# A change to a kernel

A Trainium2 kernel in raw Bass. Each change is traced through the code before it is run; then its result is given, and at the end why.

## The inputs

From the reference program:

~~~python
D_MODEL = 1024
BATCH = 1
SEQ = 512
DEPTH = 2
N_MEM = 256
HEAD_DIM = 64
ROPE_DIM = HEAD_DIM // 4
ROPE_THETA = 500000.0
RMS_EPS = 1e-6
N_TOK_HEADS = 12
N_MEM_HEADS = 4
MIX_WIDTH = (N_TOK_HEADS + N_MEM_HEADS) * HEAD_DIM
MEM_Q = N_MEM_HEADS * HEAD_DIM
D_FF = ((8 * D_MODEL // 3 + 255) // 256) * 256
Q_BLOCK = 128
DSA_KV_RANK = 128
DSA_NOPE = HEAD_DIM - ROPE_DIM
IDX_HEADS = 8
IDX_DIM = 64
DSA_TOPK_MAX = 256
DSA_COLS = [N_TOK_HEADS * HEAD_DIM, DSA_KV_RANK, ROPE_DIM,
            IDX_HEADS * IDX_DIM, IDX_DIM, IDX_HEADS, MEM_Q]
NSA_GROUPS = 2
NSA_HPG = N_TOK_HEADS // NSA_GROUPS
CMP_LEN = 32
CMP_STRIDE = 16
CMP_HIDDEN = 128
SLC_LEN = 64
SLC_TOP_MAX = 16
WIN = 512
NSA_Q_BLOCK = 64
FORCE_SCORE = 1e9
NSA_KV = NSA_GROUPS * HEAD_DIM
NSA_COLS = [N_TOK_HEADS * HEAD_DIM, NSA_KV, NSA_KV, NSA_KV, NSA_KV, NSA_KV, NSA_KV,
            N_TOK_HEADS * 3, MEM_Q]
N_A = (DEPTH + 1) // 2
N_B = DEPTH // 2
N_MIXERS = 2
N_GLA_LAYERS = (DEPTH + 1) // 2
def setup_inputs(seed=0):
    out = dict(first_inputs(seed))
    for name, value in second_inputs(seed + 1).items():
        if name != "x":
            out[name + "_2"] = value
    return out
def setup_inputs(seed=0):
    import zlib
    import numpy as np
    out = dict(_drawn_inputs(seed))
    spreads = {}
    factors = {'mem_norm': 8.0,
     'dsa_ckv_norm': 4.453,
     'nsa_cmp_pos_k': 64.0,
     'gla_b_gate_up_2': 8.0,
     'swa_sinks_2': 8.0,
     'ffn_norm': 3.913,
     'nsa_cmp_pos_v': 5.606,
     'nsa_cmp_k_w1': 4.038,
     'nsa_cmp_k_w2': 3.84}
    for name, (base, spread) in spreads.items():
        noise = np.random.default_rng([zlib.crc32(name.encode()), seed]).standard_normal(out[name].shape)
        drawn = base * np.exp(spread * noise) if base else spread * noise
        out[name] = __import__('jax').numpy.asarray(drawn.astype(out[name].dtype))
    for name, factor in factors.items():
        out[name] = (out[name] * factor).astype(out[name].dtype)
    return out
~~~

## The kernel

This version passes the check below. Parts that the changes do not touch are left out, as marked.

~~~python
from contextlib import ExitStack
import numpy as np
import concourse.bass as bass
from concourse import mybir
F32 = mybir.dt.float32
F32R = mybir.dt.float32r
BF16 = mybir.dt.bfloat16
I32 = mybir.dt.int32
ALU = mybir.AluOpType
ACT = mybir.ActivationFunctionType
AX = mybir.AxisListType
P = 128
# ... lines 13 to 27 left out
EPS = 1e-6
# ... lines 29 to 145 left out
def program(nc, A):
    with ExitStack() as ctx:
# ... lines 148 to 278 left out
        eps = sb("eps", [P, 1])
# ... lines 280 to 286 left out
        nmax = sb("nmax", [P, 9])
# ... lines 288 to 323 left out
        consts_made = sem("consts_made")
# ... lines 325 to 427 left out
        def _(pool):
# ... lines 429 to 511 left out
            for qt, after in ((1, "mk1.0"), (2, "mv1"), (3, "q0.0")):
                rests(start, CHUNK[after] + AHEAD)
                start = CHUNK[after] + AHEAD
                if qt == 1:
                    pool.wait_ge(consts_made, 2)
# ... lines 517 to 533 left out
        def _(pe):
# ... lines 535 to 775 left out
            pe.sem_inc(transposed, 2)
            pe.sem_inc(pv_done, 2)
            pe.wait_ge(consts_made, 1)
# ... lines 779 to 794 left out
            pe.wait_ge(consts_made, 2)
# ... lines 796 to 998 left out
                if l == 1:
                    column_tile("sk", norm="mixpre1")
                    column_tile("sv")
                    sum_late("mixpre1")
                    inverse_late("mixpre1")
                    column_tile("sq0")
                    to_tokens("sv", diag)
                    for j in range(1, KT):
                        column_tile(f"sq{j}")
                    wait_evacuated(pe, "svT")
                    pe.wait_ge(k_split, 13)
                    def banks_free():
                        for j in (KT - 2, KT - 1):
                            wait_evacuated(pe, f"sq{j}")
                    attention_stream(pe, STREAMS[2], lambda at: attention_begin(at, banks_free), pair_of_heads)
                    concat("scat", "swa1", UNIT0["swa1"] + 32)
                for j in range(KT):
                    column_tile(f"mix{l}.{j}", (h_hi, h_lo) if l else (gla_hi, gla_lo), cat=None if j else "scat" if l else "gla")
                sum_squares(f"mixpost{l}")
                for half in range(2):
                    up(f"mup{l}{half}", HALF_FT, f"mlppre{l}")
                    if half:
                        sum_squares(f"mlppre{l}")
                    down(f"mdown{l}{half}", mact_hi, mact_lo, HALF_FT, 2, 2, 2 * FT + HALF_FT * (2 * l + half))
                sum_squares(f"mlppost{l}")
        @block.scalar
        def _(act):
            following = [0]
            def split(t, per=0, i=0):
                act.wait_ge(raw_loaded[t % RAW], 16 * (t // RAW + 1) + 16 * per // RAW * i)
                if per or t >= RING:
                    act.wait_ge(chunks_used, t - RING + 1 + per * i)
                nc.scalar.activation(w_hi[:, t % RING, :], w_raw[:, t % RAW, :], ACT.Copy).then_inc(hi_ready, 1)
            def split_ahead(t):
                while following[0] <= min(t + AHEAD, N_CHUNKS - 1):
                    split(following[0])
                    following[0] += 1
            def product(name, c=None):
                n = dict(JOBS)[name]
                if n:
                    split_ahead(CHUNK[name] + n - 1)
                wait_product(act, name)
            def move(name, out, src=None, func=ACT.Copy, **how):
                product(name)
                nc.scalar.activation(out, of(name)[:, 0:SEQ] if src is None else src, func, **how).then_inc(evacuated[JOB[name] % 2], 1)
            def square(k, name, src, n=SEQ, ready=None, later=0):
                b = 9 * SUMS.index(name)
                if b or k >= 2:
                    act.wait_ge(sq_added, b + k if k >= 2 else b)
                nc.scalar.activation(sq[:, k % 2, 0:n], src, ACT.Square).then_inc(sq_done, 1)
            def deviation(job, n=SEQ, scale=1.0):
                if job[4:] in ROOTED:
                    wait_evacuated(act, job)
                    nc.scalar.activation(root[:, :], inv_root[:, :], ACT.Sqrt).then_inc(root_ready, 1)
                    return
                product(job)
                nc.scalar.activation(root[:, 0:n // P], of(job)[:, 0:n // P], ACT.Sqrt, scale=scale, bias=eps[:, 0:1]).then_inc(evacuated[JOB[job] % 2], 1)
            def round_gained(name, added):
                for k in range(KT):
                    act.wait_ge(x_added[k % 2], added + k // 2 + 1)
# ... lines 1059 to 1064 stand in the diff
            def index_logits(qt):
                n_ = (qt + 1) * P
                def relu(h):
                    n = (qt - 1) * IDX_HEADS + h
                    act.wait_ge(idx_ready, n + 1)
                    if n >= 2:
                        act.wait_ge(idx_weighed, n - 1)
                    nc.scalar.activation(relu_l[:, n % 2, 0:n_], index_bank(n)[:, 0:n_], ACT.Relu).then_inc(idx_relu, 1)
                relu(0)
                for h in range(IDX_HEADS):
                    if h + 1 < IDX_HEADS:
                        relu(h + 1)
                    n = (qt - 1) * IDX_HEADS + h
                    act.wait_ge(idx_relu, n + 1)
                    if n >= 2:
                        act.wait_ge(idx_added, n - 1)
                    nc.scalar.activation(weighed[n % 2][:, 0:n_], relu_l[:, n % 2, 0:n_], ACT.Identity,
                                         scale=widx[:, qt, h:h + 1]).then_inc(idx_weighed, 1)
            def round_queries(kind, j, tile):
                for part, hi, _ in both_heads(kind, j, tile):
                    nc.scalar.activation(hi, part, ACT.Copy).then_inc(q_rounded, 1)
            def round_keys(raw, hi):
                for part, _, to, _ in both_groups(raw, hi):
                    nc.scalar.activation(to, part, ACT.Copy).then_inc(k_rounded, 1)
            def exponentials(kind, pair, u, i):
                _, qt, br = attention_unit(kind, u)
                per = PER_PAIR[kind]
                g, s4 = UNIT0[kind] + pair * per + u, slot_of(kind, u)
                act.wait_ge(max_ready, g + 1 + per * i)
                act.wait_ge(transposed, g + 1 + per * i)
                if compressed(kind, u):
                    nc.scalar.activation(prob[:, g % 2, 0:P], c_shift[:, :, :].rearrange("p a c -> p (a c)"), ACT.Exp).then_inc(probs_ready, 1)
                    return
                n = P * len(key_tiles(kind, qt, br))
                nc.scalar.activation(prob[:, g % 2, 0:n], score_bank[bank_of(kind, u)][:, 0:n], ACT.Exp, bias=nmax[:, s4:s4 + 1],
                                     accum_out=psum_p[:, s4:s4 + 1]).then_inc(probs_ready, 1)
                if kind.startswith("swa") and u % TT == TT - 1:
                    four = slice(s4 - TT + 1, s4 + 1)
                    act.wait_ge(sink_shifted, heads_before(kind, u) + 1 + 2 * i)
                    nc.scalar.activation(sinkexp[:, four], sink_shift[:, four], ACT.Exp).then_inc(sink_ready, 1)
            def move_transposed(kind, pair, u, i):
                _, qt, br = attention_unit(kind, u)
                per = PER_PAIR[kind]
                g, n = UNIT0[kind] + pair * per + u, P if compressed(kind, u) else P * len(key_tiles(kind, qt, br))
                act.wait_ge(transposed, g + 3 + per * i)
                act.wait_ge(pv_done, g + 1 + per * i)
                nc.scalar.activation(probT[:, g % 2, 0:n], probT_bank[g % 2][:, 0:n], ACT.Copy).then_inc(probT_ready[g % 2], 1)
            def attention_begin(at):
                for u in range(3):
                    exponentials(*at(u))
                for u in range(2):
                    if not moved_by_vector(at(u)[0], u):
                        move_transposed(*at(u))
            def pair_of_heads(per, at):
                for u in range(per):
                    if at(u + 3):
                        exponentials(*at(u + 3))
                    if at(u + 2) and not moved_by_vector(at(u + 2)[0], at(u + 2)[2]):
                        move_transposed(*at(u + 2))
            def concat(prefix, n):
                hi, _ = concat_of(n)
                for j in range(KT):
                    name = f"{prefix}.{j}"
                    product(name)
                    nc.scalar.activation(hi[:, j, :], of(name)[:, :], ACT.Copy).then_inc(cat_rounded, 1)
            def loop(t0, steps, per, body):
                split_ahead(t0 - 1)
                over = t0 + per * steps + AHEAD > N_CHUNKS
                with act.Fori(0, steps - over) as i:
                    body(i, lambda u: split(t0 + u + AHEAD, per, i))
                following[0] = t0 + per * (steps - over) + AHEAD
                if over:
                    last = steps - 1
                    body(last, lambda u: split_ahead(t0 + per * last + u))
            def up_gated(l):
                t0 = CHUNK[f"up{l}.0"]
                def body(i, ahead):
                    for f in range(2):
                        c = FT * l + f
                        ahead(2 * f)
                        act.wait_ge(gate_normed, c + 1 + 2 * i)
                        nc.scalar.activation(sq[:, f, :], sq[:, f, :], ACT.Silu).then_inc(silu_done, 1)
                        ahead(2 * f + 1)
                        act.wait_ge(act_made, c + 1 + 2 * i)
                        nc.scalar.activation(act_hi[:, bass.ds(2 * i + f, 1), :].rearrange("p a n -> p (a n)"), tmp[:, f, :], ACT.Copy).then_inc(act_rounded, 1)
                loop(t0, FT // 2, 4, body)
            def up_relu(l, half):
                t0, n0 = CHUNK[f"mup{l}{half}.0"], JOB[f"mup{l}{half}.0"]
                c0 = 2 * FT + HALF_FT * (2 * l + half)
                def body(i, ahead):
                    for f in range(4):
                        ahead(f)
                        act.wait_ge(chunks_used, t0 + f + 1 + 4 * i)
                        act.wait_ge(act_made, c0 + f - 1 + 4 * i)
                        nc.scalar.activation(sq[:, f % 2, :], bank[(n0 + f) % 2][:, :], ACT.Relu).then_inc(relu_done, 1)
                        act.wait_ge(act_made, c0 + f + 1 + 4 * i)
                        nc.scalar.activation(mact_hi[:, bass.ds(4 * i + f, 1), :].rearrange("p a n -> p (a n)"), tmp[:, f % 2, :], ACT.Copy).then_inc(act_rounded, 1)
                loop(t0, HALF_FT // 4, 4, body)
            def down(prefix, per_tile, step, name, src):
                t0, n0 = CHUNK[f"{prefix}.0"], JOB[f"{prefix}.0"]
                def body(i, ahead):
                    for j in range(step):
                        for c in range(per_tile):
                            ahead(j * per_tile + c)
                        act.wait_ge(evacuated[(n0 + j) % 2], (n0 + j) // 2 + 1 + step // 2 * i)
                        act.wait_ge(sq_added, 9 * SUMS.index(name) + j + step * i)
                        tile = src[:, bass.ds(step * i + j, 1), :].rearrange("p a n -> p (a n)")
                        if name in ("attn1", "final"):
                            scale = gains_at(name, j + step * i) if name == "attn1" else both_gains[:, bass.ds(j + step * i, 1)]
                            nc.scalar.activation(h_hi[:, bass.ds(step * i + j, 1), :].rearrange("p a n -> p (a n)"), tile, ACT.Identity,
                                                 scale=scale).then_inc(gain_rounded, 1)
                        nc.scalar.activation(sq[:, j % 2, :], tile, ACT.Square).then_inc(sq_done, 1)
                        if name == "final":
                            act.wait_ge(gained_sq_added, j + 1 + step * i)
                            nc.scalar.activation(tmp[:, j % 2, :], tile, ACT.Square,
                                                 scale=cols[:, bass.ds(GAINS.index("final") * KT + j + step * i, 1)]).then_inc(gained_sq_done, 1)
# ... lines 1181 to 1191 stand in the diff
                nc.scalar.activation(h_hi[:, k, :], x[:, k, :], ACT.Identity, scale=col("attn0", k)).then_inc(gain_rounded, 1)
                square(k, "attn0", x[:, k, :])
                if k in (2, 5):
                    split_ahead((2, 5).index(k) - AHEAD)
            split_ahead(-1)
            def memory_hi(l):
                for k in range(KT):
                    nc.scalar.activation(mem_hi[l][:, k, :], memx[:, k, :], ACT.Identity, scale=col(f"mem{l}", k)).then_inc(mem_rounded, 1)
            def memory_keys(l, j):
                move(f"mk{l}.{j}", k_mem[:, l, j, :], of(f"mk{l}.{j}")[:, 0:N_MEM])
            def memory_values(l):
                name = f"mv{l}"
                product(name)
                act.wait_ge(diag_ready, INVERSES.index("meminv") + 1)
                for n in range(2):
                    r = nc.scalar.activation(v_mem[:, l, n, :], of(name)[:, n * 2 * P:(n + 1) * 2 * P], ACT.Identity, scale=rstd_mcol[:, n:n + 1])
                r.then_inc(evacuated[JOB[name] % 2], 1)
            move("kx", kx[:, :])
            root_late("attn0")
            act.wait_ge(mem_in, 16)
            for k in range(KT):
                square(k, "mem", memx[:, k, :], N_MEM)
            move("qidx0", qidx[:, 0, :])
            memory_hi(0)
            move("qidx1", qidx[:, 1, :])
            move("qidx2", qidx[:, 2, :])
            deviation("memsum", N_MEM)
            act.wait_ge(roped, 1)
            nc.scalar.activation(kidx2[HD:P, :], kx[0:HD, :], ACT.Copy).then_inc(kidx_copied, 1)
            memory_hi(1)
            move("qidx3", qidx[:, 3, :])
            move("widxT", widx[:, :, :], of("widxT")[:, :].rearrange("p (a n) -> p a n", a=TT)[:, :, 96:96 + IDX_HEADS],
                 scale=IDX_HEADS ** -0.5 * IDX_DIM ** -0.5)
            for j in range(2):
                memory_keys(0, j)
            product("ckv")
            nc.scalar.activation(ckv[:, :], of("ckv")[:, :], ACT.Copy).then_inc(act_step, 1)
            nc.scalar.activation(sq[:, 0, :], of("ckv")[:, :], ACT.Square).then_inc(evacuated[JOB["ckv"] % 2], 1)
            memory_values(0)
            act.wait_ge(ckv_mean, 1)
            nc.scalar.activation(root[:, :], inv_root[:, :], ACT.Sqrt).then_inc(root_ready, 1)
            wait_evacuated(act, "widxT")
            index_logits(1)
            for j in range(2):
                memory_keys(1, j)
            index_logits(2)
            move("dsa_k", dsa_k[:, :])
            wait_evacuated(act, "dsa_k")
            for o in (0, HD):
                nc.scalar.activation(dsa_k[o:o + ROPE, :], kx[HD:HD + ROPE, :], ACT.Copy).then_inc(act_step, 1)
            move("dsa_v", dsa_v[:, :, :], of("dsa_v")[:, 0:TT * HD].rearrange("p (a n) -> p a n", a=TT))
            memory_values(1)
            act.wait_ge(act_step, 3)
            nc.scalar.activation(k_dsa[0][:, :], dsa_k[:, :], ACT.Copy).then_inc(k_rounded, 1)
            index_logits(3)
            def round_rotated0(j):
                act.wait_ge(roped, 6 + j)
                round_queries("dsa", j, q0[:, j, :])
            for j in range(6):
                move(f"q0.{j}", q0[:, j, :], scale=SCALE)
            for j in range(3):
                round_rotated0(j)
            move("qmem0.0", qmem0[:, 0, :], scale=SCALE)
# ... lines 1255 to 1260 stand in the diff
                    wait_product(act, f"down0.{KT - 1}")
                    for c in range(2):
                        act.dma_start(cmp_w1[c][:, :, :], A["cmp_w1"][c]).then_inc(cmp_in, 16)
                        act.dma_start(cmp_pos[c][:, :, :], A["cmp_pos"][c]).then_inc(cmp_in, 16)
                    act.dma_start(cmp_w2k[:, :], A["cmp_w2k"]).then_inc(cmp_in, 16)
# ... lines 1266 to 1271 stand in the diff
                        act.wait_ge(roped, 14 + j)
                        round_queries("nsa0", j, q1r[:, j % 2, :])
                    move("kw", k_raw[:, 1, :])
                    move("q1.0", q1[:, 0, :], scale=SCALE)
                    move("q1.1", q1[:, 1, :], scale=SCALE)
                    act.wait_ge(roped, 12)
                    round_keys(k_raw[:, 0, :], k_nsa[0][:, 0:2, :])
                    move("cmp_hk", cmp_hk[:, :], of("cmp_hk")[:, 0:2 * N_CMP], ACT.Gelu_apprx_tanh)
                    move("q1.2", q1[:, 2, :], scale=SCALE)
                    act.wait_ge(roped, 13)
                    round_keys(k_raw[:, 1, :], k_nsa[0][:, 2:4, :])
                    hidden = of("cmp_hv")[:, 0:2 * N_CMP].rearrange("p (g c) -> p g c", g=2)
                    move("cmp_hv", cmp_hv[:, :, :, 0:N_CMP], hidden.unsqueeze(2).to_broadcast([P, 2, TT, N_CMP]), ACT.Gelu_apprx_tanh)
                    move("q1.3", q1[:, 3, :], scale=SCALE)
                    move("cmp_k", k_cmp[:, :], of("cmp_k")[:, 0:2 * N_CMP])
                    product("cmp_v")
                    for a in range(TT):
                        rows = slice(32 * a, 32 * a + 32)
# ... lines 1290 to 1295 stand in the diff
                    act.wait_ge(diag_ready, INVERSES.index("inv.attn1") + 1)
                    def values(name, first):
                        product(name)
                        for n in range(2):
                            r = nc.scalar.activation(v_nsa[:, first + n, :], of(name)[:, n * 2 * P:(n + 1) * 2 * P], ACT.Identity,
                                                     scale=inv_root[:, first + n:first + n + 1])
                        r.then_inc(evacuated[JOB[name] % 2], 1)
                    values("vsw.a", 0)
                    round_rotated(2)
                    values("vsw.b", 2)
                    round_rotated(3)
                    move("gates", diag[:, :])
                    round_rotated(4)
                    move("qmem1.0", qmem1[:, 0, :], scale=SCALE)
                    round_rotated(5)
                    product("gatesT")
# ... lines 1312 to 1319 stand in the diff
                    wait_evacuated(act, f"wo{l}.{j}")
# ... lines 1321 to 1327 stand in the diff
            move("glr", glr[:, :])
            split_ahead(CHUNK["gk0"])
            act.wait_ge(mean_made, 1)
            nc.scalar.activation(rinv[:, 0:2 * TT], oscale[:, 0:2 * TT], ACT.Sqrt, bias=eps[:, 0:1]).then_inc(root_ready, 1)
            def gate_exponentials(h):
                act.wait_ge(gz_ready, h + 1)
                if h:
                    act.wait_ge(g_cummed, 3 * h)
                nc.scalar.activation(g_ab[:, :], gate_bank[h][:, :], ACT.Abs, bias=col(f"gla_b{h}")).then_inc(g_absed, 1)
                act.wait_ge(g_absed, h + 1)
                nc.scalar.activation(g_ab[:, :], g_ab[:, :], ACT.Exp, scale=-1.0).then_inc(act_step, 1)
                act.wait_ge(act_step, 4 + h)
                nc.scalar.activation(g_ab[:, :], g_ab[:, :], ACT.Ln, bias=1.0).then_inc(g_logged, 1)
                act.wait_ge(g_cummed, 3 * h + 3)
                act.wait_ge(g_gated, 3 * h)
                nc.scalar.activation(g_exp[:, :], g_cum[:, :], ACT.Exp, scale=1.0 / GATE_NORM).then_inc(g_exped, 1)
                nc.scalar.activation(g_inv[:, :], g_cum[:, :], ACT.Exp, scale=-1.0 / GATE_NORM).then_inc(g_exped, 1)
                act.wait_ge(g_diffed, h + 1)
                nc.scalar.activation(g_end[:, :], g_end[:, :], ACT.Exp, scale=1.0 / GATE_NORM).then_inc(g_exped, 1)
            def gla_values(h, part):
                name, first = f"gv{h}.{part}", 2 * (part == "b")
                product(name)
                for n in range(2):
                    r = nc.scalar.activation(gv[:, first + n, 2 * h * P:(2 * h + 2) * P], of(name)[:, n * 2 * P:(n + 1) * 2 * P], ACT.Identity,
                                             scale=mean_sq[:, first + n:first + n + 1])
                r.then_inc(evacuated[JOB[name] % 2], 1)
            for name in GLA_QK:
                move(name, (gk if name[1] == "k" else gq)[:, int(name[2]), :])
                if name in ("gq0", "gk2", "gq2"):
                    gate_exponentials(("gq0", "gk2", "gq2").index(name))
            act.wait_ge(diag_ready, INVERSES.index("inv.mixpre0") + 1)
            gla_values(0, "a")
            gla_values(0, "b")
            gate_exponentials(3)
            for h in range(1, 4):
                for part in "ab":
                    gla_values(h, part)
            for stage, h in GLA_STAGES:
                if stage == "gate":
                    product(f"gg{h}")
                    wait_evacuated(act, f"gg{h}")
                    nc.scalar.activation(gsilu[:, h, :], gsilu[:, h, :], ACT.Silu).then_inc(g_silu, 1)
                elif stage == "keys":
                    name = f"gket{h}"
                    move(name, k_endT[:, h % 2, :, :], of(name)[:, :].rearrange("p (a n) -> p a n", a=TT))
                elif stage == "outputs":
                    for j in range(2):
                        name = f"go{h}.{j}"
                        product(name)
                        if h:
                            wait_product(act, f"gosum{h - 1}")
                        nc.scalar.activation(g_o[j][:, h, :], of(name)[:, :], ACT.Copy).then_inc(act_step, 1)
                        nc.scalar.activation(sq[:, j, :], of(name)[:, :], ACT.Square).then_inc(evacuated[JOB[name] % 2], 1)
                elif stage == "sum":
                    deviation(f"gosum{h}", scale=float(KT // 2))
                elif stage == "split":
                    wait_product(act, "go3.1")
                    for j in range(2):
                        act.wait_ge(go_made, 2 * h + j + 1)
                        nc.scalar.activation(gla_hi[:, 2 * h + j, :], gsilu[:, 2 * h + j, :], ACT.Copy).then_inc(go_rounded, 1)
            for l in range(DEPTH):
# ... lines 1389 to 1394 stand in the diff
                    split_ahead(CHUNK["sq0"])
                    move("svT", sv[:, :, :], of("svT")[:, :].rearrange("p (a n) -> p a n", a=TT))
                    for j in range(KT - 1):
                        split_ahead(CHUNK[f"sq{j}"])
                        act.wait_ge(swa_biased, j + 3)
                        round_queries("swa0", j, sq_q[:, j, :])
                    split_ahead(CHUNK[f"sq{KT - 1}"])
                    def begin_then_round(at):
                        attention_begin(at)
# ... lines 1404 to 1410 stand in the diff
                    square(j, f"mixpost{l}", m[:, j, :])
                deviation(f"sum.mixpost{l}")
                round_gained(f"mlppre{l}", KT * l)
                for half in range(2):
                    up_relu(l, half)
                    down(f"mdown{l}{half}", 2, 2, *((f"mlppost{l}", m) if half else (f"mlppre{l}", x)))
                deviation(f"sum.mlppost{l}")
                if l == 0:
                    round_gained("mixpre1", KT // 2)
                    for k in range(KT):
                        square(k, "mixpre1", x[:, k, :])
                else:
                    for k in range(KT):
                        act.wait_ge(x_added[k % 2], KT * l + KT // 2 + k // 2 + 1)
                        act.dma_start(A["out"][k], x[:, k, :]).then_inc(stored, 16)
            act.wait_ge(stored, 16 * KT)
        @block.vector
        def _(dve):
            steps = [0]
            def step(ins):
                steps[0] += 1
                ins.then_inc(dve_step, 1)
                dve.wait_ge(dve_step, steps[0])
            def zero_sum(name):
                nc.vector.memset(sqacc[:, :], 0.0).then_inc(sq_added, 1)
            def add_square(k, name, n=SEQ, per=0, i=0):
                b = SUMS.index(name)
                dve.wait_ge(sq_done, KT * b + k + 1 + per * i)
                dve.wait_ge(sq_added, 9 * b + k + 1 + per * i)
                nc.vector.tensor_tensor(sqacc[:, 0:n], sqacc[:, 0:n], sq[:, k % 2, 0:n], ALU.add).then_inc(sq_added, 1)
            def roots_on_diagonal(job, n=SEQ):
                a = n // P
                if job[4:] in ROOTED:
                    wait_product(dve, job)
                    nc.vector.tensor_tensor(inv_root[:, :], of(job)[:, 0:TT], eps_out[:, :], ALU.add).then_inc(evacuated[JOB[job] % 2], 1)
                    dve.wait_ge(root_ready, ROOTED.index(job[4:]) + 1)
                wait_evacuated(dve, job)
                step(nc.vector.reciprocal(inv_root[:, 0:a], root[:, 0:a]))
                on_diagonal(inv_root, a)
            def on_diagonal(by_token, a=TT):
                nc.vector.scalar_tensor_tensor(diag[:, 0:a * P].rearrange("p (a n) -> p a n", a=a), ident[:, :].unsqueeze(1).to_broadcast([P, a, P]),
                                               float(D), by_token[:, 0:a].unsqueeze(2).to_broadcast([P, a, P]), ALU.mult, ALU.mult).then_inc(diag_ready, 1)
            def roots_of_two_norms():
                dve.wait_ge(late_sum, LATE.index("mixpre0") + 1)
                step(nc.vector.tensor_scalar(mean_sq[:, :], late_sum_bank[:, 0:TT], EPS, None, ALU.add))
                step(nc.vector.reciprocal(mean_sq[:, :], mean_sq[:, :]))
                nc.vector.tensor_copy(oscale[:, 0:TT], late_sum_bank[:, 0:TT])
                nc.vector.tensor_tensor(oscale[:, TT:2 * TT], late_sum_bank[:, TT:2 * TT], mean_sq[:, :], ALU.mult).then_inc(mean_made, 1)
                dve.wait_ge(root_ready, ROOTED.index("mixpre0") + 1)
                step(nc.vector.reciprocal(oscale[:, 0:2 * TT], rinv[:, 0:2 * TT]))
                step(nc.vector.tensor_tensor(mean_sq[:, :], oscale[:, 0:TT], oscale[:, TT:2 * TT], ALU.mult))
                on_diagonal(mean_sq)
            def inverse(job, n=SEQ):
                roots_on_diagonal(job, n)
                wait_product(dve, inverse_of(job))
                return of(inverse_of(job))[:, 0:n]
            def release(job):
                dve.sem_inc(evacuated[JOB[inverse_of(job)] % 2], 1)
            def rope(name, tables=(rope_c, rope_s)):
                raw, out, t = rope_tile(name)
# ... lines 1471 to 1508 left out
            def maximum(kind, pair, u, i):
# ... lines 1510 to 1523 left out
                if kind.startswith("swa"):
# ... lines 1525 to 1528 left out
                    nc.vector.tensor_tensor(nmax[:, s4:s4 + 1], rawmax[:, s4:s4 + 1], nsinks[:, bass.ds(head, 1)], ALU.min).then_inc(max_ready, 1)
                    if u % TT == TT - 1:
                        four = slice(s4 - TT + 1, s4 + 1)
                        dve.wait_ge(max_ready, g + 1 + per * i)
                        nc.vector.tensor_scalar(sink_shift[:, four], nmax[:, four], sinks[:, bass.ds(head, 1)], None, ALU.add).then_inc(sink_shifted, 1)
                else:
                    nc.vector.tensor_reduce(nmax[:, s4:s4 + 1], src, AX.X, ALU.max, negate=True).then_inc(max_ready, 1)
# ... lines 1536 to 1627 left out
                dve.wait_ge(late_inverse, SPREAD.index(name) + 1)
                step(nc.vector.tensor_copy(out[:, :], late_inverse_bank[:, :]))
            def up_gated(l):
                n0, t0 = JOB[f"up{l}.0"], CHUNK[f"up{l}.0"]
                with dve.Fori(0, FT // 2) as i:
                    for f in range(2):
                        c = FT * l + f
                        b = n0 + 2 * f
                        dve.wait_ge(chunks_used, t0 + 2 * f + 1 + 4 * i)
                        nc.vector.tensor_tensor(sq[:, f, :], bank[b % 2][:, :], rstd_late[:, :], ALU.mult).then_inc(gate_normed, 1)
                        dve.wait_ge(gate_normed, c + 1 + 2 * i)
                        dve.sem_inc(evacuated[b % 2], 1)
                        dve.wait_ge(chunks_used, t0 + 2 * f + 2 + 4 * i)
                        nc.vector.tensor_tensor(tmp[:, f, :], bank[(b + 1) % 2][:, :], rstd_late[:, :], ALU.mult).then_inc(up_normed, 1)
                        dve.wait_ge(up_normed, c + 1 + 2 * i)
                        dve.sem_inc(evacuated[(b + 1) % 2], 1)
                        dve.wait_ge(silu_done, c + 1 + 2 * i)
                        nc.vector.tensor_tensor(tmp[:, f, :], sq[:, f, :], tmp[:, f, :], ALU.mult).then_inc(act_made, 1)
                        dve.wait_ge(act_rounded, c + 1 + 2 * i)
                        j = bass.ds(2 * i + f, 1)
                        nc.vector.tensor_tensor(act_lo[:, j, :].rearrange("p a n -> p (a n)"), tmp[:, f, :],
                                                act_hi[:, j, :].rearrange("p a n -> p (a n)").bitcast(F32), ALU.subtract).then_inc(act_ready, 1)
            def up_relu(l, half):
                n0, t0 = JOB[f"mup{l}{half}.0"], CHUNK[f"mup{l}{half}.0"]
                c0, r0 = 2 * FT + HALF_FT * (2 * l + half), HALF_FT * (2 * l + half)
                with dve.Fori(0, HALF_FT // 4) as i:
                    for f in range(4):
                        b = n0 + f
                        dve.wait_ge(relu_done, r0 + f + 1 + 4 * i)
                        nc.vector.tensor_tensor(tmp[:, f % 2, :], sq[:, f % 2, :], bank[b % 2][:, :], ALU.mult).then_inc(act_made, 1)
                        dve.wait_ge(act_made, c0 + f + 1 + 4 * i)
                        dve.sem_inc(evacuated[b % 2], 1)
                        dve.wait_ge(act_rounded, c0 + f + 1 + 4 * i)
                        j = bass.ds(4 * i + f, 1)
                        nc.vector.tensor_tensor(mact_lo[:, j, :].rearrange("p a n -> p (a n)"), tmp[:, f % 2, :],
                                                mact_hi[:, j, :].rearrange("p a n -> p (a n)").bitcast(F32), ALU.subtract).then_inc(act_ready, 1)
            def down(prefix, per_tile, step_, name, dst, add):
                n0, t0 = JOB[f"{prefix}.0"], CHUNK[f"{prefix}.0"]
                zero_sum(name)
                if name == "final":
                    nc.vector.memset(spare[:, :], 0.0).then_inc(gained_sq_added, 2)
                with dve.Fori(0, KT // step_) as i:
                    for j in range(step_):
                        b = bank[(n0 + j) % 2][:, :]
                        d = dst[:, bass.ds(step_ * i + j, 1), :].rearrange("p a n -> p (a n)")
                        dve.wait_ge(chunks_used, t0 + (j + 1) * per_tile + step_ * per_tile * i)
                        ins = nc.vector.tensor_tensor(d, d, b, ALU.add) if add else nc.vector.tensor_copy(d, b)
                        ins.then_inc(evacuated[(n0 + j) % 2], 1)
                        if name in ("attn1", "final"):
                            follow = "attn1" if name == "attn1" else "mixpre0"
                            scale = gains_at(name, j + step_ * i) if name == "attn1" else both_gains[:, bass.ds(j + step_ * i, 1)]
                            dve.wait_ge(gain_rounded, KT * GAINED.index(follow) + j + 1 + step_ * i)
                            hi, lo = (part[:, bass.ds(step_ * i + j, 1), :].rearrange("p a n -> p (a n)") for part in (h_hi, h_lo))
                            nc.vector.scalar_tensor_tensor(lo, d, scale, hi.bitcast(F32),
                                                           ALU.mult, ALU.subtract).then_inc(gain_split[j % 2], 1)
                        add_square(j, name, per=step_, i=i)
                        if name == "final":
                            dve.wait_ge(gained_sq_done, j + 1 + step_ * i)
                            dve.wait_ge(gained_sq_added, j + 2 + step_ * i)
                            nc.vector.tensor_tensor(spare[:, :], spare[:, :], tmp[:, j % 2, :], ALU.add).then_inc(gained_sq_added, 1)
# ... lines 1688 to 1695 stand in the diff
                add_square(k, "attn0")
            dve.wait_ge(consts_in, 128)
            of_final, of_next = (slice(GAINS.index(n) * KT, (GAINS.index(n) + 1) * KT) for n in ("final", "mixpre0"))
            nc.vector.tensor_tensor(both_gains[:, :], cols[:, of_final], cols[:, of_next], ALU.mult)
            nc.vector.tensor_copy(ident_b[:, :], ident[:, :])
            nc.vector.tensor_copy(masks_b[:, :], masks[:, :])
            nc.vector.tensor_scalar(nsinks[:, :], sinks[:, :], -1.0, None, ALU.mult).then_inc(consts_made, 1)
            index_top(0)
            inverse_late("attn0", rstd_dsa)
            tables = table_c, table_s
            nc.vector.tensor_tensor(table_c[:, :], rope_c[:, :], rstd_dsa[:, :], ALU.mult)
            step(nc.vector.tensor_tensor(table_s[:, :], rope_s[:, :], rstd_dsa[:, :], ALU.mult))
            step(nc.vector.tensor_scalar(mean_sq[:, :], late_sum_bank[:, 0:TT], EPS, None, ALU.add))
            nc.vector.tensor_scalar(eps_x[:, :], mean_sq[:, :], EPS, None, ALU.mult)
            def memory_lo(l):
                for k in range(KT):
                    dve.wait_ge(mem_rounded, KT * l + k + 1)
                    nc.vector.scalar_tensor_tensor(mem_lo[l][:, k, :], memx[:, k, :], col(f"mem{l}", k), mem_hi[l][:, k, :].bitcast(F32),
                                                   ALU.mult, ALU.subtract).then_inc(mem_split, 1)
            def memory_scaled(l):
                for j in range(2):
                    wait_evacuated(dve, f"mk{l}.{j}")
                nc.vector.tensor_tensor(k_mem[:, l, :, :], k_mem[:, l, :, :], rstd_mem[:, :].unsqueeze(1).to_broadcast([P, 2, N_MEM]),
                                        ALU.mult).then_inc(mem_scaled, 1)
            zero_sum("mem")
            for k in range(KT):
                add_square(k, "mem", N_MEM)
            rope("kx", tables)
            memory_lo(0)
            rope("qidx0", tables)
            wait_evacuated(dve, "memsum")
            step(nc.vector.reciprocal(rstd_mcol[:, :], root[:, 0:2]))
            on_diagonal(rstd_mcol, 2)
            memory_lo(1)
            rope("qidx1", tables)
            wait_product(dve, "meminv")
            nc.vector.tensor_copy(rstd_mem[:, :], of("meminv")[:, 0:N_MEM]).then_inc(evacuated[JOB["meminv"] % 2], 1)
            rope("qidx2", tables)
            rope("qidx3", tables)
            wait_product(dve, "ckvsum")
            nc.vector.scalar_tensor_tensor(inv_root[:, :], of("ckvsum")[:, 0:TT], float(D // RANK), eps_x[:, :], ALU.mult, ALU.add).then_inc(
                evacuated[JOB["ckvsum"] % 2], 1)
            wait_evacuated(dve, "ckvsum")
            dve.sem_inc(ckv_mean, 1)
            dve.wait_ge(root_ready, ROOTED.index("ckv") + 1)
            step(nc.vector.reciprocal(inv_root, root))
            on_diagonal(inv_root)
            memory_scaled(0)
            wait_product(dve, "ckvinv")
            nc.vector.scalar_tensor_tensor(ckv_n[:, :], ckv[:, :], col("ckv"), of("ckvinv")[:, :], ALU.mult, ALU.mult).then_inc(
                evacuated[JOB["ckvinv"] % 2], 1)
            wait_evacuated(dve, "ckvinv")
            dve.sem_inc(ckv_normed, 1)
            index_top(1)
            rest_of_keys(0, dsa_k[:, :], k_dsa[0][:, :], k_dsa[1][:, :])
            index_top(2)
            memory_scaled(1)
            index_top(3)
            for j in range(6):
                rope(f"q0.{j}", tables)
# ... lines 1756 to 1893 left out
            for l in range(DEPTH):
# ... lines 1895 to 1953 left out
                for half in range(2):
                    up_relu(l, half)
                    if half:
                        wait_product(dve, f"sum.mlppre{l}")
                        nc.vector.tensor_scalar(mean_sq[:, :], of(f"sum.mlppre{l}")[:, 0:TT], EPS, None, ALU.add).then_inc(
                            evacuated[JOB[f"sum.mlppre{l}"] % 2], 1)
                        wait_evacuated(dve, f"sum.mlppre{l}")
                        step(nc.vector.scalar_tensor_tensor(eps_out[:, :], mean_sq[:, :], EPS, mean_sq[:, :], ALU.mult, ALU.mult))
# ... lines 1962 to 2074 left out
~~~

## The check

Each version is built for the chip and then run in the instruction-level simulator with its race detector on. The run must end, and the outputs must be finite and agree with the reference within bounds. A version can fail by a data race, a semaphore race, a deadlock, NaN or inf, wrong values, a read of memory that it has not written, or a refusal by the build. The simulator fills memory that was never written with NaN and refuses most reads of bytes that still belong to an earlier tile.

## Change 1, to the kernel above

~~~diff
--- before.py
+++ after.py
@@ -1059,6 +1059,8 @@
                     nc.scalar.activation(h_hi[:, k, :], x[:, k, :], ACT.Identity, scale=col(name, k)).then_inc(gain_rounded, 1)
                     if k % 2:
                         nc.scalar.activation(gained[:, k // 2, :], x[:, k, :], ACT.Identity, scale=col(name, k)).then_inc(gain_made, 1)
+            def call(func):
+                nc.scalar.activation(nmax[:, 8:9], eps[:, 0:1], func)
             def root_late(name):
                 act.wait_ge(late_sum, LATE.index(name) + 1)
                 nc.scalar.activation(root[:, :], late_sum_bank[:, 0:TT], ACT.Sqrt, bias=eps[:, 0:1]).then_inc(root_ready, 1)
@@ -1181,11 +1183,12 @@
                 loop(t0, KT // step, step * per_tile, body)
             act.sem_inc(probs_ready, 2)
             act.sem_inc(probT_ready[0], 1)
+            act.wait_ge(consts_made, 1)
+            call(ACT.Sqrt)
             act.dma_start(cols[:, :], A["cols"]).then_inc(cols_in, 16)
             for dst, src in ((ident[:, :], A["ident"]), (masks[:, :], A["masks"]), (perm[:, :], A["perm"]), (rope_c[:, :], A["rope_c"]),
                              (rope_s[:, :], A["rope_s"]), (w_uk[:, :], A["w_uk"]), (w_uv[:, :], A["w_uv"]), (sinks[:, :], A["sinks"])):
                 act.dma_start(dst, src).then_inc(consts_in, 16)
-            act.wait_ge(consts_made, 1)
             act.wait_ge(cols_in, 16)
             for k in range(KT):
                 act.wait_ge(x_in[k], 16)
@@ -1255,6 +1258,7 @@
             for j in range(3, 6):
                 round_rotated0(j)
             move("qmem0.1", qmem0[:, 1, :], scale=SCALE)
+            call(ACT.Exp)
             attention_stream(act, STREAMS[0], attention_begin, pair_of_heads)
             for l in range(DEPTH):
                 if l == 1:
@@ -1266,6 +1270,7 @@
                     act.dma_start(cmp_w2v[:, :], A["cmp_w2v"]).then_inc(cmp_in, 16)
                     move("ks", k_raw[:, 0, :])
                     root_late("attn1")
+                    call(ACT.Gelu_apprx_tanh)
                     for name in ("kc", "vc"):
                         split_ahead(CHUNK[name])
                     def round_rotated(j):
@@ -1290,6 +1295,7 @@
                         r = nc.scalar.activation(v_cmp[rows, :, a * HD:(a + 1) * HD],
                                                  of("cmp_v")[rows, 0:2 * HD].rearrange("p (g n) -> p g n", g=2), ACT.Copy)
                     r.then_inc(evacuated[JOB["cmp_v"] % 2], 1)
+                    call(ACT.Sigmoid)
                     for j in range(4, 6):
                         move(f"q1.{j}", q1[:, j, :], scale=SCALE)
                         round_rotated(j - 4)
@@ -1312,8 +1318,10 @@
                     for a in range(TT):
                         r = nc.scalar.activation(gates[:, a, :], of("gatesT")[:, a * P:a * P + 3 * TOK_HEADS], ACT.Sigmoid, scale=inv_root[:, a:a + 1])
                     r.then_inc(evacuated[JOB["gatesT"] % 2], 1)
+                    call(ACT.Exp)
                     move("qmem1.1", qmem1[:, 1, :], scale=SCALE)
                     attention_stream(act, STREAMS[1], attention_begin, pair_of_heads)
+                call(ACT.Sqrt)
                 concat(f"cat{l}", l)
                 for j in range(KT):
                     split_ahead(CHUNK[f"wo{l}.{j}"])
@@ -1321,7 +1329,9 @@
                     nc.scalar.activation(h_hi[:, j, :], x[:, j, :], ACT.Identity, scale=col(f"ffn{l}", j)).then_inc(gain_rounded, 1)
                     square(j, f"ffn{l}", x[:, j, :])
                 root_late(f"ffn{l}")
+                call(ACT.Silu)
                 up_gated(l)
+                call(ACT.Sqrt)
                 down(f"down{l}", 3, 4, "attn1" if l == 0 else "final", x)
             act.dma_start(w_gate[:, :], A["w_gate"]).then_inc(gla_in, 16)
             act.dma_start(gla_mask[:, :], A["gla_mask"]).then_inc(gla_in, 16)
@@ -1389,6 +1399,7 @@
                 if l == 1:
                     split_ahead(CHUNK["sk"])
                     root_late("mixpre1")
+                    call(ACT.Exp)
                     split_ahead(CHUNK["sv"])
                     act.wait_ge(swa_biased, 1)
                     round_keys(sk[:, :], k_swa[0])
@@ -1404,7 +1415,10 @@
                         act.wait_ge(swa_biased, KT + 2)
                         round_queries("swa0", KT - 1, sq_q[:, KT - 1, :])
                     attention_stream(act, STREAMS[2], begin_then_round, pair_of_heads)
+                    call(ACT.Sqrt)
                     concat("scat", 2)
+                else:
+                    call(ACT.Sqrt)
                 for j in range(KT):
                     split_ahead(CHUNK[f"mix{l}.{j}"])
                     wait_evacuated(act, f"mix{l}.{j}")
@@ -1688,8 +1702,7 @@
             dve.sem_inc(o_done, 2)
             dve.sem_inc(probT_ready[1], 1)
             nc.vector.memset(ones[:, :], 1.0 / D)
-            nc.vector.memset(eps[:, :], EPS)
-            dve.sem_inc(consts_made, 1)
+            nc.vector.memset(eps[:, :], EPS).then_inc(consts_made, 1)
             zero_sum("attn0")
             for k in range(KT):
                 rest_late("attn0", k)
~~~

### Trace

1. Hunks in order.
- 1059: new helper `call(func)`, a ScalarE activation that reads `eps[:, 0:1]` and writes `nmax[:, 8:9]`, with no increment.
- 1181: `act.wait_ge(consts_made, 1)` moves above the constant DMAs, and `call(ACT.Sqrt)` follows it.
- 1255: `call(ACT.Exp)` before `STREAMS[0]`.
- 1266 and 1290: `call(ACT.Gelu_apprx_tanh)` and `call(ACT.Sigmoid)` in layer 1.
- 1312: `call(ACT.Exp)` before `qmem1.1` and `STREAMS[1]`, and `call(ACT.Sqrt)` before `concat` in both layers.
- 1321: `call(ACT.Silu)` before `up_gated`, `call(ACT.Sqrt)` before `down`.
- 1389 and 1404: `call(ACT.Exp)` before `STREAMS[2]`, `call(ACT.Sqrt)` after it, and `call(ACT.Sqrt)` in the `else` arm.
- 1688: the `consts_made` increment moves from `dve.sem_inc` onto the memset of `eps`.

2. Operands of `call`. `eps = sb("eps", [P, 1])` and `nmax = sb("nmax", [P, 9])`: column 8 is the ninth and last, so `8:9` is in bounds. Both are used elsewhere as fp32-style scalar columns, and ScalarE may read and write SBUF. Shapes are [128, 1] on both sides. No memory is added.
Every function appears elsewhere on ScalarE without a bias tile: Sqrt in `deviation`, Exp with `scale=-1.0`, Silu on `sq`, Sigmoid for `gates`, Gelu in `move`. No new table function enters. The Trainium skill's page on ScalarE activation tables gives a limit of eight sets per NEFF and says the back end places loads itself; the list of functions is unchanged, so the limit is not approached by a new function. The build has no ground here to refuse.

3. Is `eps` written before the first `call`? The writer is `nc.vector.memset(eps[:, :], EPS).then_inc(consts_made, 1)`. ScalarE runs `act.wait_ge(consts_made, 1)` and then `call(ACT.Sqrt)`. The increment now sits on the producing instruction, so it fires at completion. The Trainium skill's page on PSUM says exactly that engine-attached updates fire on completion, while a sequencer-only increment need not. The new form is the stricter one. Closed. Values: sqrt(1e-6) is 0.001, and Exp, Silu, Sigmoid and Gelu of 1e-6 are finite.

4. Does `ones` stay covered? `nc.vector.memset(ones[:, :], 1.0 / D)` has no increment and precedes the memset of `eps` on VectorE. The same skill page calls the VectorE queue strict FIFO. TensorE waits `consts_made` 1. The increment of the second memset comes after the first memset in that queue, so `ones` is covered.
Totals: the memset gives 1, and the `nsinks` instruction gives the second. `pool.wait_ge(consts_made, 2)` and `pe.wait_ge(consts_made, 2)` can be met only after both, as before. Both increments come from one engine in one order; no semaphore race.

5. Can the earlier wait deadlock? ScalarE now waits before it issues `cols` and the eight constant loads. VectorE's path to the increment is `dve.sem_inc(o_done, 2)`, `dve.sem_inc(probT_ready[1], 1)`, then two memsets: no wait among them. VectorE's `dve.wait_ge(consts_in, 128)` comes later. ScalarE's own `probs_ready` and `probT_ready[0]` increments still precede the wait. So ScalarE always advances to issue 8 × 16 = 128 on `consts_in`. No cycle.

6. Who else touches `nmax` column 8? `exponentials` reads `nmax[:, s4:s4 + 1]`, and `maximum` writes the same column; `s4 = slot_of(kind, u)`. The body of `slot_of` is left out. For swa the slice `s4 - TT + 1 : s4 + 1` at `u % 4 == 3` fits two heads of four query tiles. For nsa, if a head has one compressed unit (`c_shift` rearranged from `p a c`) and four tiles on each of two branches, nine units would explain nine columns. So a unit may own column 8, and the question is whether it races with a `call`.

7. Suppose a late nsa unit, number 8, owns it. The Exp `call` stands before `attention_stream(act, STREAMS[1], ...)`. For VectorE to write the maximum of unit 8, TensorE must have formed its scores. If the score banks are reused within nine units, that needs ScalarE's earlier exponentials in the same stream, which follow the `call` on ScalarE's FIFO queue. The bank map is in left-out lines, so this is inference, not proof.
Any VectorE write would then be after the `call`, and `act.wait_ge(max_ready, g + 1 + per * i)` orders the exponential's read after that write. The dummy value could not reach the exponential.
At the other end, `call(ACT.Sqrt)` follows the whole stream: ScalarE has waited for the last unit's `max_ready` before its last exponential, so VectorE's column writes are done. The column's reader in `exponentials` is ScalarE itself, and the `transposed` chain covers that read.

8. Suppose instead the compressed unit owns column 8. `exponentials` returns early for it with `c_shift` and no `bias=nmax`, so column 8 of `nmax` would be unread there. The printed non-compressed write is in the `else` arm of `maximum`; whether a compressed unit writes it is left out. Under this reading column 8 is simply idle, which suits a dummy target. The residual risk is an early VectorE write of column 8 during the ScalarE projection moves.

9. Swa: does `sink_shift` read column 8? `nmax[:, four]` spans four columns ending at `s4`; with eight units in aligned fours, columns 0–3 and 4–7. The final read by VectorE is followed by `sink_shifted`, which ScalarE awaits for `sinkexp`, before the `call(ACT.Sqrt)` that follows the stream. No conflict even there.

10. `call` against `call`: write after write on one column by one engine. Between first and second, ScalarE passes many waits on its own increments, such as `act.wait_ge(act_step, 3)`. Between Silu and Sqrt, `up_gated` waits `act_made`, which VectorE raises only after `silu_done`, an increment later than the `call`. Between Exp and the Sqrt after a stream, `transposed` and `max_ready` chains pass. Sqrt in layer 0's `else` follows the Sqrt before `down1` with all of `down` and the GLA stages between. Closed.

11. Neighbours. `call(ACT.Silu)` follows `root_late`, whose `root` and `root_ready` are untouched. `call(ACT.Sqrt)` before `down` sits after the loop, so `following[0]` and the chunk splits do not move. No `call` increments anything, so every literal count in `act_step`, `g_absed`, `probs_ready` and `sq_done` stands. The `else` arm binds to `if l == 1`, so `mix` tiles run in both layers.

12. Weighing. The purpose is to bring table switches forward into waiting time; arithmetic of the program is unaffected. No certain fault appears. The riskiest access is the unsynchronised write of `nmax[:, 8:9]` before `STREAMS[1]`; should a unit own that column, `act.wait_ge(max_ready, g + 1 + per * i)` orders its maximum before the read, and the stream's order probably puts that maximum after the `call`. The remaining doubt is the unseen `slot_of` and a possible early write, which would show as a data race. The forecast is a pass.

Verdict before the run: it passes the check (chance of passing: 88 in 100).

### Result

The version passed the check.

## Why change 1 passed

A near version failed with a data race:

~~~text
RaceCondition: Single-core race (core 0)
READ(eps) without proper synchronization with prior op WRITE(eps) which is DVE instruction #2, but this READ is only synchronized with DVE instructions through #0.
Prior Instruction I-12568 : DVE Memset out=[dt.float32@eps_set:[[1, 128], [1, 1]]] mode=Const constant=897988541 
Current Instruction I-9056 : ACT Activation wait:S[consts_made]>=1 out=[dt.float32@nmax_set+8:[[9, 128], [1, 1]]] in=[dt.float32@eps_set:[[1, 128], [1, 1]], 0, 1, 0] func=ActivationFunctionType.Sqrt 
~~~

From that version to this one:

~~~diff
--- before.py
+++ after.py
@@ -1703,6 +1703,5 @@
             dve.sem_inc(probT_ready[1], 1)
             nc.vector.memset(ones[:, :], 1.0 / D)
-            nc.vector.memset(eps[:, :], EPS)
-            dve.sem_inc(consts_made, 1)
+            nc.vector.memset(eps[:, :], EPS).then_inc(consts_made, 1)
             zero_sum("attn0")
             for k in range(KT):
~~~

The change adds `call(func)`, which reads `eps[:, 0:1]`, and places the first one, `call(ACT.Sqrt)`, right after `act.wait_ge(consts_made, 1)`. That wait therefore has to prove that the memset of `eps` has finished. It does, because the increment rides on the writer: `nc.vector.memset(eps[:, :], EPS).then_inc(consts_made, 1)`.

The near version kept the plain memset followed by `dve.sem_inc(consts_made, 1)`. Its message names this pair: the read of `eps` by the ACT Activation with function Sqrt, waiting `S[consts_made]>=1`, against DVE instruction #2, the Memset of `eps`. The wait covered DVE only "through #0". The rule is in the Trainium skill's PSUM page: an update attached to an engine instruction fires on completion, while a sequencer instruction waits only until earlier ones are dispatched.

The kernel before the change held the same memset and `dve.sem_inc`, and passed. There the same wait was followed by `act.wait_ge(cols_in, 16)`, the `x_in` waits and squares, and the first printed use of `eps` was in `root_late`, behind `act.wait_ge(late_sum, ...)`. From `k = 2` on, `square` waits `sq_added`, whose printed increments ride on VectorE instructions queued after the memset of `eps`, so those waits already ordered the read.

Column `nmax[:, 8:9]` is in bounds; whether a unit owns it depends on the unprinted `slot_of`.

On a chip. No chip run of this version is shown, and a pass in the simulator leaves that open.

The trace in hindsight. The forecast was right. Step 3 decided it: it tied the read of `eps` to the increment on the memset and cited the completion rule, which the near version's message bears out.

Steps 6 to 9 rested on left-out lines: the body of `slot_of`, the bank map and part of `maximum`. The pass settles, for the simulator, that no unordered access to `nmax` column 8 was reported. It does not show which unit, if any, owns that column. Step 2's view that the build has no ground to refuse is confirmed by the pass.

To carry over. When a new instruction is placed directly behind a semaphore wait and reads a buffer that only this wait orders after its write, check that the increment is not a separate `sem_inc` with neither a wait that covers the write nor a drain before it; an increment attached to the instruction that writes that buffer serves.
